# A change to a kernel

A Trainium2 kernel in Tile. Each change is traced through the code before it is run; then its result is given, and at the end why.

## The inputs

From the reference program:

~~~python
D_MODEL = 1024
BATCH = 1
SEQ = 1024
DEPTH = 1
CHUNK = 64
A_HEADS = 8
A_DK = 128
A_DV = 128
A_CONV = 4
A_W = A_HEADS * A_DV
B_HEADS = 16
B_DH = 64
B_W = B_HEADS * B_DH
B_PREV_CHUNKS = 8
B_MAX_REL = 256
B_REL_SIZE = CHUNK - 1 + B_MAX_REL + 1
D_FF = 2816
FFN_CONV = 3
N_BRANCHES = 2
IN_SPLITS = (3 * A_W, 4 * A_W, 4 * A_W + A_HEADS, 4 * A_W + 2 * A_HEADS,
             4 * A_W + 2 * A_HEADS + B_W, 4 * A_W + 2 * A_HEADS + 2 * B_W,
             4 * A_W + 2 * A_HEADS + 3 * B_W)
IN_COLS = 4 * A_W + 2 * A_HEADS + 3 * B_W + N_BRANCHES * D_MODEL
DEEPNORM_ALPHA = (2.0 * DEPTH) ** 0.25
DEEPNORM_BETA = (8.0 * DEPTH) ** -0.25
LN_EPS = 1e-5
RMS_EPS = 1e-6
L2_EPS = 1e-6
NEG_INF = -1e30
kernel_name = "hybrid_deltanet_bandattn_convffn_deepnorm_adaln"
_drawn_inputs = setup_inputs
def setup_inputs(seed: int = 0) -> dict:
    key = jax.random.key(seed)
    ks = jax.random.split(key, 24)
    def nrm(k, shape, scale):
        return jax.random.normal(k, shape, jnp.float32) * scale
    L = DEPTH
    x = nrm(ks[0], (BATCH, SEQ, D_MODEL), 1.0)
    c = nrm(ks[1], (BATCH, D_MODEL), 1.0)
    w_ada = nrm(ks[2], (L, D_MODEL, 6 * D_MODEL), D_MODEL ** -0.5)
    b_ada = nrm(ks[3], (L, 6 * D_MODEL), 0.02)
    w_in = nrm(ks[4], (L, D_MODEL, IN_COLS), D_MODEL ** -0.5)
    b_gate = nrm(ks[5], (L, N_BRANCHES * D_MODEL), 0.1)
    conv_a = nrm(ks[6], (L, A_CONV, 3 * A_W), A_CONV ** -0.5)
    a_log = jnp.log(jax.random.uniform(ks[7], (L, A_HEADS), jnp.float32, minval=1.0, maxval=16.0))
    dt = jnp.exp(jax.random.uniform(ks[8], (L, A_HEADS), jnp.float32,
                                    minval=math.log(1e-3), maxval=math.log(1e-1)))
    dt_bias = dt + jnp.log(-jnp.expm1(-dt))
    norm_a = 1.0 + nrm(ks[9], (L, A_DV), 0.05)
    rel_bias = nrm(ks[10], (L, B_HEADS, B_REL_SIZE), 0.2)
    w_branch_a = nrm(ks[11], (L, A_W, D_MODEL), A_W ** -0.5)
    w_branch_b = nrm(ks[12], (L, B_W, D_MODEL), B_W ** -0.5)
    w_o = nrm(ks[13], (L, D_MODEL, D_MODEL), DEEPNORM_BETA * D_MODEL ** -0.5)
    ln1_g = 1.0 + nrm(ks[14], (L, D_MODEL), 0.05)
    ln1_b = nrm(ks[15], (L, D_MODEL), 0.02)
    w_up = nrm(ks[16], (L, D_MODEL, 2 * D_FF), D_MODEL ** -0.5)
    conv_ffn = nrm(ks[17], (L, FFN_CONV, 2 * D_FF), FFN_CONV ** -0.5)
    b_conv_ffn = nrm(ks[18], (L, 2 * D_FF), 0.02)
    w_down = nrm(ks[19], (L, D_FF, D_MODEL), DEEPNORM_BETA * D_FF ** -0.5)
    ln2_g = 1.0 + nrm(ks[20], (L, D_MODEL), 0.05)
    ln2_b = nrm(ks[21], (L, D_MODEL), 0.02)
    return {"x": x, "c": c, "w_ada": w_ada, "b_ada": b_ada, "w_in": w_in, "b_gate": b_gate,
            "conv_a": conv_a, "a_log": a_log, "dt_bias": dt_bias, "norm_a": norm_a,
            "rel_bias": rel_bias, "w_branch_a": w_branch_a, "w_branch_b": w_branch_b, "w_o": w_o,
            "ln1_g": ln1_g, "ln1_b": ln1_b, "w_up": w_up, "conv_ffn": conv_ffn,
            "b_conv_ffn": b_conv_ffn, "w_down": w_down, "ln2_g": ln2_g, "ln2_b": ln2_b}
def setup_inputs(seed=0):
    import zlib
    import numpy as np
    out = dict(_drawn_inputs(seed))
    spreads = {}
    factors = {'b_ada': 3.365,
     'b_gate': 8.0,
     'norm_a': 6.548,
     'rel_bias': 8.0,
     'ln1_b': 2.762,
     'b_conv_ffn': 8.0,
     'ln2_b': 2.756}
    for name, (base, spread) in spreads.items():
        noise = np.random.default_rng([zlib.crc32(name.encode()), seed]).standard_normal(out[name].shape)
        drawn = base * np.exp(spread * noise) if base else spread * noise
        out[name] = __import__('jax').numpy.asarray(drawn.astype(out[name].dtype))
    for name, factor in factors.items():
        out[name] = (out[name] * factor).astype(out[name].dtype)
    return out
~~~

## The kernel

This version passes the check below. Parts that the changes do not touch are left out, as marked.

~~~python
import math
from contextlib import ExitStack, contextmanager, nullcontext
import concourse.bass as bass
import concourse.tile as tile
from concourse import mybir
from concourse.masks import make_identity
from concourse._compat import with_exitstack
F32 = mybir.dt.float32
F32R = mybir.dt.float32r
AF = mybir.ActivationFunctionType
ALU = mybir.AluOpType
AX = mybir.AxisListType
PSUM = bass.MemoryType.PSUM
DRAM = bass.MemoryType.DRAM
P = 128
S = 1024
D = 1024
NK = 8
NT = 8
HA = 8
# ... lines 21 to 27 left out
PC = 2000
NB = {}
RB = 3
WB = 3
LAG0 = 2
# ... lines 33 to 39 stand in the diff
PO = ((1, 5, 2, 3, 7, 6, 4), (1, 5, 2, 3, 7, 6, 4))
ED = ((4,0),(5,0),(5,1),(6,0))
MS = 6
HEAD0 = 8
FILL = (120, 124, 100, 112, 125, 130, 140, 110)
# ... lines 45 to 49 left out
_T, _E0, _E1 = ([f"{n}{i}" for i in range(m)] for n, m in (("T", 4), ("A", 7), ("B", 7)))
def _at(group, step_, n, first=0):
    return tuple((group, first + step_ * i) for i in range(n))
OB = (*_T, *_E0[0::2], *_E1[0:4], *_at("GO", 1024, 4))
MA = (_E1[5], _E1[6], _E0[1], "SA", _E0[3], "GT", _E0[5], "SB")
AT = {
    "wa": (*_E1[0:6], _T[2], _T[3]), "xj": tuple(_E0[2:7]), "h32": (_E1[6], "SA"), "wab": (_E0[0],),
    "acc0": _at("G", 256, 2, 2048), "acc1": _at("G", 512, 2), "v0": _at("G", 128, 4, 2816), "rab": _at("G", 0, 1, 3328), "abt": _at("G", 0, 1, 1024),
    "bb": _at("G", 0, 1, 3456), "mc": _at("G", 2, 4, 3472), "work": ("FT",),
    "tri": _at("C", 0, 1), "tt0": _at("C", 0, 1, 256),
    "hbg": _at("C", 0, 1, 512), "beta": _at("C", 0, 1, 528), "gc": _at("C", 0, 1, 592),
    "eg": _at("C", 0, 1, 656), "al": _at("C", 0, 1, 720), "dtb": _at("C", 0, 1, 728),
    "one": _at("C", 0, 1, 736),
    "tmp": tuple(_T), "dT": _at("G", 0, 1), "fa": _at("G", 0, 1, 1024), "dd": _at("G", 0, 1, 2048),
    "xt": _at("G", 0, 1, 3072), "zd": _at("G", 0, 1, 3584),
    "ft": _at("F", 256, 2), "pr": _at("F", 256, 2, 512), "gt": _at("GG", 512, 2),
    "vn": _at("V", 128, 3), "sn": _at("V", 128, 3, 384), "jk": _at("V", 0, 1, 768),
    **{n: (_E0[i], _E1[i]) for i, n in enumerate(("y0", "y1", "am", "at", "kd", "vs", "sz"))},
# ... lines 68 to 79 stand in the diff
    "h2": _at("GL", 0, 1, 3072),
    "t2": ("T0", "T1", "T2", "T3"), "t3": ("A0", "A2", "A4", "A6"), "t4": ("B5", "B6", "A1", "A3"),
    "t2f": (*_at("TE", 512, 2), *_at("TO", 512, 2)),
    "t3f": (*_at("UE", 512, 2), *_at("UO", 512, 2)),
    "wop": ("W3", "W4", "W5", "W6", "W7", "W8", "FT", "B4", "SA"),
    "wop0": ("W3", "W4", "W5", "W6", "W7", "W8", "SA"), "wr": ("W0", "W1", "W2", "GT"),
    "ws": _at("S", 512, 2), "u": _at("U", 512, 2), "cc": ("B0", "B1", "B2"),
    "yy": ("B3", ("GF", 0), ("GF", 1024)), "c5": _at("GF", 512, 2, 2048), "u2": _at("GF", 512, 2, 3072),
    "dop": ("A0", "A2", "A4", "A6", "T0", "T1", "T2", "T3", "W3", "W4", "W5", "W6", "W7", "W8", "FT", "B4",
            *_at("L", 1024, 8)),
    "dwr": ("W0", "W1", "W2", "B5", "B6"), "dgr": (*_at("GR", 512, 2), *_at("GS", 512, 2)),
    "gfb": ("B2",), "gb2": ("B0", "B1"), "gb1": ("SA", "B3"), "sq": ("A1", "A3"),
    "acc": _at("ACC", 1024, 8), "xr": _at("XR", 1024, 4),
}
RINGS = {"d": (0, 1, 2), "c": (3, 4), "m": (5, 6), "i": (7,), "px": (3,), "pm": (4,),
         "qkv": (0, 1), "s": (5, 6, 2), "pt": (3, 4), "po": (7,),
         "a": (0, 1), "b": (5, 6, 2), "mod": (7,),
         "wo": (0, 1, 3, 4), "t": (5, 6), "X": (2, 7), "Z": (0, 3), "Y": (1, 4), "V": (5, 6),
         "dn": (2, 0, 1, 5, 4, 6, 7, 3)}
class Pool:
    def __init__(self, pool, bufs):
        self.pool, self.bufs, self.count = pool, bufs, {}
    def tile(self, shape, dtype, *, tag, name, bufs=None):
        n = bufs or self.bufs
        i = self.count.get(tag, 0)
# ... lines 105 to 117 left out
):
    nc = tc.nc
    PE, DVE, ACT, POOL, SP = nc.tensor, nc.vector, nc.scalar, nc.gpsimd, nc.sync
# ... lines 121 to 124 left out
        if key in dbg:
# ... lines 126 to 128 left out
    class Chain:
        def __init__(self, engine, ins):
            self.engine, self.ins = engine, ins
        def __getattr__(self, op):
            def call(*args, **kw):
                with tc.issue_after(self.ins) if self.ins else nullcontext():
                    r = getattr(self.engine, op)(*args, **kw)
                self.ins = r.ins
                return r
            return call
    def split(h, l, src, he, le):
        if he is ACT or isinstance(he, Chain):
            he.copy(h, src)
        else:
            he.tensor_copy(h, src)
        return le.tensor_tensor(l, src, f(h), ALU.subtract).ins
    def load_split(h, l, src, he, le, a=1, cuts=1):
        raw = W.tile([P, 1024], F32, tag="raw", bufs=RB, name=nm("raw"))
# ... lines 147 to 153 stand in the diff
    def kview(w, c0, n):
        return w[:, c0:c0 + n].rearrange("(k p) n -> p k n", p=P)
    x2, out2 = x[0], out[0]
    w_ada2, w_in2 = w_ada[0], w_in[0]
    w_up2, w_down2, w_o2 = w_up[0], w_down[0], w_o[0]
    wbr = (w_branch_a[0], w_branch_b[0])
    cst = ctx.enter_context(pool("cst"))
    scr = ctx.enter_context(pool("scr", space=DRAM))
    oa_d = scr.tile([NK, P, S], F32, tag="oa_d", name="oa_d")
# ... lines 163 to 170 left out
    ident = cst.tile([P, P], F32, tag="ident", name="ident")
    make_identity(nc, ident)
    mhalf = cst.tile([P, 2 * NT], F32, tag="mhalf", name="mhalf")
    POOL.memset(mhalf, -0.5)
# ... lines 175 to 182 left out
    def nm(s):
        uid[0] += 1
        return f"{s}_{uid[0]}"
    W = ctx.enter_context(pool("W"))
# ... lines 187 to 191 left out
    turn, groups = {}, {}
    def group(key, slot, n, dtype=F32):
        if slot in ("hh", "hl"):
            groups[key] = hpool.tile([P, n], dtype, tag=slot, name=nm(slot))
        else:
            groups[key] = place(slot, [P, n], dtype, slot)
    def place(at, shape, dtype, name):
        if isinstance(at, str):
            if at[0] == "W":
                i = int(at[1:])
                return W.pool.tile(shape, dtype, tag=f"{('raw', 'wh', 'wl')[i // 3]}_{i % 3}", name=nm(name), bufs=1)
            return slots.tile(shape, dtype, tag=at, name=nm(name))
        v = groups[at[0]][:, at[1]:at[1] + math.prod(shape[1:])]
        if len(shape) == 3:
            v = v.rearrange("p (a b) -> p a b", a=shape[1])
        elif len(shape) == 4:
            v = v.rearrange("p (a b c) -> p a b c", a=shape[1], b=shape[2])
        return v
    def step(ring, seq):
        i = turn.get(ring, 0)
        turn[ring] = i + 1
        return seq[i % len(seq)]
    def ring(key, shape, dtype=F32):
        return place(step(key, AT[key]), shape, dtype, key)
    def pbank(name, ring_):
        b = step("ps_" + ring_, RINGS[ring_])
        return banks.tile([P, 512], F32, tag=f"b{b}", name=name, bufs=1)
    def mtile(name, tag="m"):
# ... lines 220 to 226 stand in the diff
        return (wh.rearrange("p (a b) -> p a b", a=a), wl.rearrange("p (a b) -> p a b", a=a))
    def mm_fm(ps, w, rh, rl, n, ks=range(NK)):
        wh, wl = w
        for k in ks:
            for a, r in ((wh, rh), (wh, rl), (wl, rh)):
                i = PE.matmul(ps, a[:, k, :], r[k][:, 512 * n:512 * n + 512],
                              start=(k == 0 and a is wh and r is rh),
                              stop=(k == NK - 1 and a is wl))
# ... lines 235 to 237 left out
    group("C", "SB", 1024)
    group("G", "G", 4096)
    tri = ring("tri", [P, P])
    POOL.memset(tri, 1.0)
    POOL.affine_select(out=tri, in_=tri, pattern=[[1, P]], compare_op=ALU.is_ge,
                       fill=0.0, base=0, channel_multiplier=-1)
    tt0 = ring("tt0", [P, 8, 32])
    POOL.memset(tt0, 0.0)
    for q in range(4):
        sl = tt0[32 * q:32 * q + 32]
        POOL.affine_select(out=sl, in_=sl, pattern=[[-1, 8], [1, 32]],
# ... lines 249 to 252 left out
    def vectors(o, group, eng=SP):
        v = ring("v0", [P, P])
        r = 0
        for s_ in group:
            n = s_.shape[0]
            eng.dma_start(v[r:r + n, :], s_)
            r += n
        pv = pbank(nm("pv"), "px")
        PE.transpose(pv[:, :r], v[:r, :], ident[:r, :r])
        ACT.copy(vt[:, o:o + r], pv[:, :r])
# ... lines 263 to 273 left out
    DVE.reciprocal(csil, csil)
# ... lines 275 to 279 left out
    pmods = pbank("pmods", "pm")
    accs, mark0 = {}, {}
    def ab_weights():
        raw = ring("rab", [P, NK, 16])
        SP.dma_start(raw, kview(w_in2, 4 * D, 16))
        wab = ring("wab", [P, NK, 32], F32R)
        split(wab[:, :, 0:16], wab[:, :, 16:32], raw, DVE, DVE)
# ... lines 287 to 292 left out
    def ada_cols(j, n):
# ... lines 294 to 301 left out
        with tc.issue_after(mark0["acc"]) if mark0 else nullcontext():
# ... lines 303 to 329 left out
    for j in range(NK):
# ... lines 331 to 333 left out
        cs = ring("mc", [P, 2])
# ... lines 335 to 337 left out
        for n in range(2):
            N = slice(512 * n, 512 * n + 512)
# ... lines 340 to 366 left out
    for n in range(2):
        N = slice(512 * n, 512 * n + 512)
# ... lines 369 to 422 left out
    dt_, dd = ring("dT", [P, NT, P]), ring("dd", [P, NT, P])
# ... lines 424 to 426 left out
    B = [slice(32 * i, 32 * i + 32) for i in range(4)]
    def big(name):
        return ring(name if name in ("y0", "y1", "am", "at", "kd", "vs", "sz") else "tmp", [P, NT, P])
# ... lines 430 to 435 left out
    def rsq(v, key, n=NT):
        r_ = sm("r" + key, n)
# ... lines 438 to 447 left out
    lane = Lane()
# ... lines 449 to 455 left out
    def halves(name, col0, use, ready=None):
        w = None if ready else wblock(kview(w_in2, col0, P), NK)
        for n in range(2):
            ps = ready[n] if ready else dhalf(nm(name))
            if not ready:
                yield from project(ps, w, n)
            use(n, slice(512 * n, 512 * n + 512), ps)
    class Conv:
        def __init__(self, h, m):
            self.ti = m * NK + h
            self.ready = pend.pop("qkv"[m], None) if h == 0 else None
            self.w = None if self.ready else wblock(kview(w_in2, self.ti * P, P), NK)
            self.y = big(f"y{m}")
            self.tail = sm("tail", 3)
        def half(self, n):
            N, ti, tail, yf = slice(512 * n, 512 * n + 512), self.ti, self.tail, flat(self.y)
            ps = self.ready[n] if self.ready else dhalf(nm("pqkv"))
            if not self.ready:
# ... lines 474 to 489 left out
    def sumsq(dst, src, junk=None):
        if junk is None:
            junk = ring("jk", [P, P])
        return ACT.activation(junk, src, AF.Square, accum_out=dst)
    def decay(h, c):
# ... lines 495 to 497 left out
        mm = c["mm"] = big("mm")
        with ExitStack() as st:
            for i in cs[0]["mid"] if h == 2 else ():
                st.enter_context(tc.issue_after(i))
            DVE.tensor_tensor(mm, gb, gc[:, h, :].unsqueeze(2).to_broadcast([P, NT, P]),
                              ALU.subtract)
            ACT.activation(flat(mm), flat(mm), AF.Abs)
            ACT.activation(flat(mm), flat(mm), AF.Exp, scale=-1.0)
# ... lines 506 to 508 left out
    def keys(h, c, g):
        kT, kd, ss = c["kT"], c["kd"], c["ss"]
        pk = mbank("pk")
        for t in range(4):
            lane.transpose(pk[:, t, :], kT[:, 4 * g + t, :], ident)
        for t in range(4):
            u = 4 * g + t
            sq = sumsq(ss[:, u:u + 1], pk[:, t, :])
        for t in range(4):
            u = 4 * g + t
            kk = DVE.tensor_scalar(kd[:, u, :], pk[:, t, :], c["mm"][:, u, P - 1:P], None, ALU.mult)
        c["keys"] = kk.ins, sq.ins
    def rates(h, c):
# ... lines 522 to 526 left out
        bkk = c["bkk"] = sm("bkk")
        DVE.tensor_tensor(bkk, bk, rk, ALU.mult)
        nbe = c["nbe"] = sm("nbe")
        DVE.scalar_tensor_tensor(nbe, bkk, -1.0, eg[:, h, :], ALU.mult, ALU.mult)
    def gram(h, c, g):
        kT, am = c["kT"], c["am"]
        pk = mbank("pkk")
        for t in range(4):
            lane.matmul(pk[:, t, :], kT[:, 4 * g + t, :], kT[:, 4 * g + t, :],
# ... lines 536 to 543 stand in the diff
        for b in range(4):
            SP.dma_start(fa_d[b].rearrange("t i j -> i t j"),
                         am[32 * b:32 * b + 32, :, 32 * b:32 * b + 32])
        fa = c["fa"] = ring("fa", [P, 32, 32])
        for q in range(4):
            SP.dma_start(fa[32 * q:32 * q + 32].rearrange("p i j -> p (i j)"),
                         fa_d.rearrange("b t i j -> (b t) (i j)"))
        POOL.memset(fa.rearrange("p i j -> p (i j)")[:, 0:1024:33], -1.0)
        POOL.memset(am[0:64, :, 64:P], 0.0)
        POOL.tensor_tensor(mm, mm, tri.unsqueeze(1).to_broadcast([P, NT, P]), ALU.mult)
    def scores(h, c, g):
        G = slice(4 * g, 4 * g + 4)
        pk = mbank("pkq")
        for t in range(4):
            lane.matmul(pk[:, t, :], c["kT"][:, 4 * g + t, :], c["qT"][:, 4 * g + t, :],
                        start=True, stop=True)
        DVE.tensor_tensor(c["at"][:, G, :], pk, c["mm"][:, G, :], ALU.mult)
    def queries(h, c, g):
        pk = mbank("pq")
        for t in range(4):
            lane.transpose(pk[:, t, :], c["qT"][:, 4 * g + t, :], ident)
        for t in range(4):
            u = NT + 4 * g + t
            sumsq(c["ss"][:, u:u + 1], pk[:, t, :], pk[:, t, :])
    def values(h, c, g):
        pv = mbank("pv")
        for t in range(4):
            lane.transpose(pv[:, t, :], c["vT"][:, 4 * g + t, :], ident)
# ... lines 572 to 574 left out
    def feed(h, n_gates, mods):
        c = cs[h]
# ... lines 577 to 583 left out
        keys(h, c, 0)
        yield 2
        yield from q.half(1)
        keys(h, c, 1)
        yield 2
        rates(h, c)
# ... lines 590 to 596 stand in the diff
            gram(h, c, g)
            yield 4
        blocks_out(h, c)
        if h == 0:
            for key in ("kT", "qT"):
# ... lines 602 to 605 left out
        c["at"] = big("at")
# ... lines 607 to 609 left out
        c["sz"], szw = big("sz"), wblock(kview(w_in2, 3 * D + h * P, P), NK)
        for n in range(2):
            ps = dhalf(nm("pz"))
            yield from project(ps, szw, n)
            ACT.activation(flat(c["sz"])[:, 512 * n:512 * n + 512], ps, AF.Silu)
            if n == 0:
# ... lines 616 to 620 left out
                POOL.tensor_tensor(flat(c["qT"]), flat(c["qT"]), flat(c["gb"]), ALU.mult)
# ... lines 622 to 625 left out
        run(mod)
        for i in range(n_gates + 1):
# ... lines 628 to 630 left out
            if i < n_gates:
                yield from gate_block(next(gates))
    def stage_solve(h, c):
        fa = c["fa"]
        ft = ring("ft", [P, 8, 32])
        POOL.tensor_copy(ft, tt0)
        for i in range(1, 32):
            pr = ring("pr", [P, 8, 32])
            DVE.tensor_tensor(pr[:, :, 0:i + 1], ft[:, :, 0:i + 1],
                              fa[:, i:i + 1, 0:i + 1].to_broadcast([P, 8, i + 1]), ALU.mult)
            DVE.tensor_reduce(ft[:, :, i:i + 1], pr[:, :, 0:i + 1], AX.X, ALU.add, negate=True)
        fr = c["fr"] = ring("pr", [P, 8, 32])
# ... lines 643 to 658 stand in the diff
    def stage_inverse(h, c):
        am = c["am"]
        B0, B1, B2, B3 = B
        lo_, hi_ = slice(0, 64), slice(64, P)
        def ibank(name, n):
            return mtile(nm(name), "i")[:, 0:NT * n].rearrange("p (t d) -> p t d", t=NT)
        px_ = ibank("pxt", 64)
        for u in range(NT):
            for i, j, o in ((B0, B1, slice(0, 32)), (B2, B3, slice(32, 64))):
                lane.matmul(px_[i, u, o], am[:, u, i], dt_[:, u, j], start=True, stop=True)
        ACT.activation(xt[B0, :, 0:32], px_[B0, :, 0:32], AF.Copy, scale=-1.0)
        ACT.activation(xt[B2, :, 32:64], px_[B2, :, 32:64], AF.Copy, scale=-1.0)
        for b in (B2, B3):
            POOL.tensor_copy(am[b, :, b], dt_[b, :, b])
        POOL.memset(am[B1, :, B0], 0.0)
        POOL.memset(am[B3, :, B2], 0.0)
        for b in (B0, B1):
            POOL.tensor_copy(am[b, :, b], dt_[b, :, b])
        yield
        py = ibank("py", 32)
        for u in range(NT):
# ... lines 680 to 687 stand in the diff
        def pairs(name):
            return mtile(nm(name), "i")[:, 0:256].rearrange("p (t d) -> p t d", d=64)
        pz = pairs("pzz")
        for u in range(NT):
            lane.matmul(pz[sides[u % 2], u // 2], am[:, u, lo_], am[:, u, hi_], start=True, stop=True)
        for i in range(2):
            ACT.activation(zd[lo_, i::2], pz[sides[i]], AF.Copy, scale=-1.0)
        POOL.memset(am[hi_, :, lo_], 0.0)
        yield
        pT = pairs("pT")
        for u in range(NT):
            lane.matmul(pT[sides[u % 2], u // 2], dd[:, u, lo_], zd[:, u], start=True, stop=True)
        ACT.copy(am[lo_, 0::2, hi_], pT[lo_])
        DVE.tensor_copy(am[lo_, 1::2, hi_], pT[hi_])
        yield
    def stage_chain(h, c):
        kT, qT, kd, vs, am, at = (c[k] for k in ("kT", "qT", "kd", "vs", "am", "at"))
        st_ = None
        so = c["so"] = sm("so")
        for t in range(NT):
            if t:
                pks = mtile(nm("pks"), "c")
                lane.matmul(pks[:, 0:P], kT[:, t, :], st_, start=True, stop=True)
# ... lines 711 to 713 left out
            pv = mtile(nm("pvn"), "c")
            lane.matmul(pv[:, 0:P], am[:, t, :], vs[:, t, :], start=True, stop=True)
            vn = ring("vn", [P, P])
            n_ = ACT.copy(vn, pv[:, 0:P])
            if t:
                c["mid" if t == 3 else "end"] = u_.ins, n_.ins
            yield
            if t < NT - 1:
                pu = mtile(nm("pu"), "c")
                lane.matmul(pu[:, 0:P], kd[:, t, :], vn, start=True, stop=True)
# ... lines 724 to 729 left out
            po = mtile(nm("po"), "c")
            lane.matmul(po[:, 0:P], at[:, t, :], vn, start=True, stop=(t == 0))
            if t:
                lane.matmul(po[:, 0:P], qT[:, t, :], st_, start=False, stop=True)
            ACT.copy(at[:, t, :], po[:, 0:P])
            sumsq(so[:, t:t + 1], po[:, 0:P], po[:, 0:P])
            st_ = sn
            yield
    def stage_out(h, c):
        at, sz, so = c["at"], c["sz"], c["so"]
# ... lines 740 to 746 stand in the diff
            for t in range(4):
                lane.transpose(pt_[:, t, :], at[:, 4 * g + t, :], ident)
            szg = flat(sz)[:, 512 * g:512 * g + 512]
            DVE.scalar_tensor_tensor(szg, flat(pt_), col("norm", 0), szg,
                                     ALU.mult, ALU.mult)
            yield
        with tc.issue_after(SP.dma_start(oa_d[h], flat(sz)).ins):
# ... lines 754 to 760 left out
    def qk_out(i, N, ps, key):
# ... lines 762 to 765 left out
        else:
            ACT.copy(hi, ps)
            DVE.tensor_tensor(lo, ps, f(hi), ALU.subtract)
        for u, t_ in enumerate((hi, lo)):
# ... lines 770 to 780 left out
    def mod_rows(cb, key="gt"):
        C = slice(2 * D + 512 * cb, 2 * D + 512 * cb + 512)
        acc = ring(key, [P, 512])
        for k0 in range(0, NK, 2):
            rv = W.tile([P, 2, 512], F32, tag="raw", bufs=RB, name=nm("raw"))
# ... lines 786 to 793 left out
        pr_ = mtile(nm("pmod"), "i")
        lane.matmul(pr_, ones, acc, start=True, stop=True)
        row = ring(key, [P, 512])[0:1, :]
        SP.dma_start(row, b_ada[:, C])
        DVE.tensor_tensor(row, row, pr_[0:1, :], ALU.add)
        SP.dma_start(mod_d[:, 512 * cb:512 * cb + 512], row)
    cs = [{} for _ in range(HA)]
# ... lines 801 to 804 left out
    def wave(stream, offset):
        with tc.high_priority(offset=offset):
            return next(stream, "end") != "end"
    run(gate_block(0))
    run(feed(0, G0, ()))
    lane.pinned = True
    older = None
    for h in range(HA - 1):
        fill, done = feed(h + 1, GA[h], (h - 1,) if h else ()), 0
        total = 4 * 48 + 48 * GA[h] + 32 + 4
        if older is None:
            waves = []
        else:
            waves = [(older, OUT0), (older, OUT0 + OUTS), (older, OUT0 + 2 * OUTS)]
        inv, chain = stage_inverse(h, cs[h]), stage_chain(h, cs[h])
        i0 = INV0 if h else INV00
        waves = [(stage_blocks(h, cs[h]), 0)] + waves if h else [(stage_blocks(h, cs[h]), i0 - 22)]
        waves += [(inv, i0 + INVS * i) for i in range(4)]
        c0 = i0 + 4 * INVS
        gaps = [WB0 if i % 3 == 0 else WA for i in range(22)]
        pos = [sum(gaps[:i]) for i in range(23)]
        waves += [(chain, c0 + (total - TAIL0 - c0) * p / pos[-1]) for p in pos]
        for stream, at_ in waves:
            while done < at_:
                done += next(fill, total)
# ... lines 830 to 832 left out
        if older is not None:
# ... lines 834 to 836 left out
        older = stage_out(h, cs[h])
    oah, oal = hh, hl
    oahk = [oah[:, k, :] for k in range(NK)]
    oalk = [oal[:, k, :] for k in range(NK)]
    vts, ma, keys_low, wb0 = {}, {}, [], []
    class Head:
        def __init__(self, h):
            self.h, self.p, self.e = h, h // 2, h % 2
            self.qs, self.kh = ring("qs", [P, S], F32R), ring("kh", [P, S], F32R)
            if h < 2:
                keys_low.append(ring("kl", [P, S], F32R))
                POOL.memset(f(keys_low[h][64:P, :]), 0.0)
            self.kl = keys_low[h % 2]
            self.bt = None
        def queries(self, N, src):
            qs = self.qs
            ACT.activation(qs[0:64, N], src, AF.Copy, scale=0.125)
            DVE.scalar_tensor_tensor(qs[64:P, N], src, 0.125, f(qs[0:64, N]), ALU.mult, ALU.subtract)
        def keys(self, N, src, at):
            kh, kl = self.kh, self.kl
            ACT.copy(kh[at:at + 64, N], src)
            SP.dma_start(f(kh[64 - at:P - at, N]), f(kh[at:at + 64, N]))
            DVE.tensor_tensor(kl[0:64, N], src, f(kh[at:at + 64, N]), ALU.subtract)
        def load(self):
            E = slice(64 * self.e, 64 * self.e + 64)
            q, k = self.p, NK + self.p
            for dst, u, i in ((self.qs[0:64], 0, q), (self.kh[0:64], 0, k), (self.qs[64:P], 1, q),
                              (self.kh[64:P], 0, k), (self.kl[0:64], 1, k)):
                SP.dma_start(f(dst), qk_d[u][i][E])
# ... lines 866 to 876 left out
    def first_pair(key):
        def load():
            return wblock(kview(w_in2, Q0 + (key == "k") * D, P), NK, cuts=2)
        def body(w):
            for n in range(2):
                N = slice(512 * n, 512 * n + 512)
                ps = pbank(nm("pqk"), "qkv")
                if n == 0:
                    mod = mod_rows(6 + (key == "k"))
                    next(mod)
                yield from project(ps, w, n)
                if n == 1:
                    run(mod)
                for e in range(2):
                    if key == "q":
                        head(e).queries(N, ps[64 * e:64 * e + 64, :])
                    else:
                        head(e).keys(N, ps[64 * e:64 * e + 64, :], 64 * e)
        return load, body, True, -1
    def late(i, last_=False):
        def body(w):
            for n in range(2):
                ps = pbank(nm("pqk"), "qkv")
                for u, _ in enumerate(project(ps, w, n)):
# ... lines 901 to 907 stand in the diff
    def v_proj(g):
        def load():
            return [wblock(w_in2[4 * P * i:4 * P * i + 4 * P,
                                 Q0 + 2 * D + 256 * g:Q0 + 2 * D + 256 * g + 256].rearrange(
                                     "(k p) n -> p k n", p=P), 4, cuts=2) for i in range(2)]
        def body(w):
            for t in range(NT):
                ps = pbank(nm("pv"), "qkv")
                for k in range(NK):
                    wh, wl = w[k // 4]
                    for r, a in ((hh, wh), (hh, wl), (hl, wh)):
                        lane.matmul(ps[:, 0:256], r[:, k, t * P:t * P + P], a[:, k % 4, :],
                                    start=(k == 0 and r is hh and a is wh),
                                    stop=(k == NK - 1 and r is hl))
# ... lines 922 to 925 left out
                for q in range(2):
                    dst = vts[2 * g + q][t // 4][:, t % 4]
                    src = ps[:, P * q:P * q + P].rearrange("p (e d) -> p e d", e=2)
                    ACT.copy(dst[:, :, 0:64], src)
                    DVE.tensor_tensor(dst[:, :, 64:P], src, f(dst[:, :, 0:64]), ALU.subtract)
        return load, body
    def branch_a(j):
        def body(w):
            ma[j] = place(MA[j], [P, S], F32, "ma")
            if j == 7:
                wb0.append(wblock(kview(wbr[1], 0, P), NK))
            for n in range(2):
                N = slice(512 * n, 512 * n + 512)
                ps = pbank(nm("pbr"), "a")
                yield from project(ps, w, n)
                gt_ = ma[j][:, N]
                SP.dma_start(gt_, gates_d[j][:, N])
# ... lines 943 to 949 stand in the diff
        def load(i):
            while i < len(items) and i not in ws:
                ws[i] = items[i][0]()
                if items[i][2]:
                    return
                i += 1
            while i in ws and not items[i][2]:
                i += 1
        load(0)
        for i, (_, body, units, after) in enumerate(items):
            if units:
                load(i + 1)
            while group_no[0] < after:
                yield None
            yield from body(ws.pop(i))
    obs, sums, due = {}, {}, {}
# ... lines 966 to 979 stand in the diff
            SP.dma_start(r_[64 * e:64 * e + 64, :],
                         rs_d[key[0], key[1], 4 * e:4 * e + 4].rearrange("(o t) q -> o (t q)", o=1).partition_broadcast(64).rearrange("p o s -> p (o s)"))
    def finish_part(key):
        p, n = key
        H = slice(512 * n, 512 * n + 512)
        POOL.tensor_tensor(obs[p][:, H], obs[p][:, H], due.pop(key), ALU.mult)
        SP.dma_start(ob_d[p][:, H], obs[p][:, H])
        if "ob" in dbg:
# ... lines 988 to 994 stand in the diff
            n = len(both)
            self.at = {(j, t): 2 * i + t - t0 for i, j in enumerate(both) for t in self.ts}
            if n == 4:
                self.at.update({b: 8 + i for i, b in enumerate(one)})
                self.parts = [[(j, t) for j in both] for t in self.ts] + [one]
            elif n == 3:
                self.at[one[0]] = 7
                self.parts = [[(j, t0) for j in both], [(j, t0 + 1) for j in both] + one]
            else:
                self.at[one[0]] = 2
                self.parts = [[(both[0], t0), (both[0], t0 + 1), one[0]]]
        def scores(self):
            res = []
            for t in self.ts:
# ... lines 1009 to 1012 left out
        def score(self, t, n, nb, i):
            hd = self.hd
            cw, c0, j0 = n // nb, 640 - n, max(0, t - 4)
            if i == 0:
                self.sb[t] = (ring("sb", [P, 640]), ring("mx", [P, 2]))
            sb, mx = self.sb[t]
            ps = pbank(nm("ps"), "s")
            for kk in (hd.kh, hd.kl):
                lane.matmul(ps[:, 0:cw], hd.qs[:, t * P:t * P + P],
                            kk[:, j0 * P + i * cw:j0 * P + (i + 1) * cw],
                            start=(kk is hd.kh), stop=(kk is hd.kl))
            DVE.tensor_tensor_reduce(
                sb[:, i * cw:(i + 1) * cw], ps[:, 0:cw], hd.bt[:, c0 + i * cw:c0 + (i + 1) * cw], -1.0,
                3.0e38 if i == 0 else mx[:, 0:1], ALU.add, ALU.min, mx[:, i:i + 1])
            if i == nb - 1:
                ACT.activation(sb[:, 0:n], sb[:, 0:n], AF.Exp, bias=mx[:, nb - 1:nb], scale=-1.0,
                               accum_out=total_of(hd, t))
        def turns(self):
            return [lambda i=i: self.turn(i) for i in range(len(self.parts))]
        def turn(self, i):
# ... lines 1033 to 1039 stand in the diff
            at = [self.at[b] for b in bl]
            if at[0] >= 8:
                self.extra = [ring(k, [P, 2, P], F32R) for k in ("phx", "plx")]
                ph, pl = self.extra
                B = slice(0, 2)
            else:
                ph, pl = self.pieces
# ... lines 1047 to 1064 stand in the diff
                src = self.pieces if i < 8 else self.extra
                i %= 8
                pm = [v[:, i:i + n, :].rearrange("p b q -> p (b q)") for v in src]
                w = vts[p][j // 4][:, j % 4, e, :]
                q0, end = (t - t0) * P, ji == len(todo) - 1
                for pi in ((0, 1), (1, 0))[end]:
                    m = 64 if pi else P
                    lane.matmul(po[0:m, q0:q0 + n * P], w[:, 0:m], pm[pi], start=(ji == 0 and pi == 0),
                                stop=(end and pi == 0))
            a0, b0 = 64 * e, 64 - 64 * e
            tmp = ring("ot", [P, 256])
            N = slice(P * t0, P * t0 + 256)
            ACT.copy(tmp[a0:a0 + 64, :], po[b0:b0 + 64, 0:256])
            DVE.tensor_tensor(obs[p][a0:a0 + 64, N], po[a0:a0 + 64, 0:256], tmp[a0:a0 + 64, :], ALU.add)
    def vals(g):
# ... lines 1080 to 1086 stand in the diff
        while done < x:
            u = next(fill, 1e9)
            if u is None:
                return
            done += u
    h, total = HA - 1, 4 * 48 + 100
    turn["ps_qkv"] = 1 if turn["ps_d"] % 3 == 1 else 0
    group("MX", "ST", 52)
    waves = [(stage_blocks(h, cs[h]), 0)] + [(older, OUT0 + OUTS * i) for i in range(3)]
    inv, chain, last = stage_inverse(h, cs[h]), stage_chain(h, cs[h]), stage_out(h, cs[h])
    waves += [(inv, INV0 + INVS * i) for i in range(4)]
    c0 = INV0 + 4 * INVS
    waves += [(chain, c0 + (total - TAIL0 - c0) * p / pos[-1]) for p in pos]
    ready = {}
    def begin(g):
        ready[g] = Group(head(0), 2 * g)
        for s_ in ready[g].scores():
            s_()
    starts = {len(waves) - 8: 0, len(waves) - 4: 1}
# ... lines 1106 to 1113 stand in the diff
                corner = place(o, [P, 640], F32, "bt")
                POOL.memset(corner[0:64, 576:640], NEG)
# ... lines 1116 to 1121 stand in the diff
    for stream in (older, chain):
        while wave(stream, PC):
            pass
    fill_to(total)
    group("LQ", "SA", 1024)
    group("X", _E1[4], 1024, F32R)
    now = ready[0]
# ... lines 1129 to 1131 left out
    for g in range(8 * NK):
        h, q = divmod(g, 4)
        p, e = divmod(h, 2)
        then = None
        if g + 1 < 8 * NK:
            h1, q1 = divmod(g + 1, 4)
# ... lines 1138 to 1147 stand in the diff
                seq.insert(0, head(h + 1).load)
        if g == 0:
            seq = [head(1).bias, T[0], lambda: fill_to(done + 4), lambda: wave(last, PC), lambda: fill_to(done + 4),
                   lambda: wave(last, PC), lambda: wave(last, PC), lambda: fill_to(done + 4)]
        for key in [k for k in due if g >= min(8 * k[0] + 8 + 2 * k[1], 8 * NK - 1)]:
# ... lines 1153 to 1156 left out
        for i, w in enumerate(seq):
            w()
            if w is owed or owed is None:
                group_no[0] = g
            fill_to(start_ + FILL[p] * share * (i + 1) / len(seq))
        owed, past, now = now.output, now, then
    owed()
    for key in list(due):
        finish_part(key)
    group_no[0] = 8 * NK
    lane.pinned = False
    group("GO", "G", 4096, F32R)
    group("M", _E1[4], 1024)
    group("GB", "FT", 1024)
    group("ST", "ST", 52)
    obh, obl = ([place(o, [P, S], F32R, "ob") for o in OB[i::2]] for i in range(2))
# ... lines 1173 to 1177 left out
    for j in range(NK):
        w = wblock(kview(wbr[1], j * P, P), NK) if j else wb0[0]
        for n in range(2):
            N = slice(512 * n, 512 * n + 512)
            ps = pbank(nm("pbr"), "b")
# ... lines 1183 to 1186 left out
            POOL.tensor_tensor(gt_, gt_, ma[j][:, N], ALU.add)
# ... lines 1188 to 1191 left out
        if j % 2 == 1 or j == NK - 1:
            for k in ([j // 2] if j < NK - 1 else range(3, NK)):
                at_ = MA[2 * k:2 * k + 2] if k < 4 else OB[2 * k - 8:2 * k - 6]
                a, b = (place(o, [P, D], F32R, "wo") for o in at_)
                load_split(a, b, w_o2[k * P:k * P + P, :], ACT, DVE)
# ... lines 1197 to 1202 left out
    def stats(halves):
        st_ = ring("st", [P, 2, 6])
        for i, v in enumerate(halves):
# ... lines 1206 to 1208 left out
        mark["stats"] = DVE.tensor_scalar(mv[:, 2:3], mv[:, 1:2], LN_EPS, None, ALU.add).ins
        mark["pow"] = POOL.tensor_tensor(mv[:, 2:3], mv[:, 2:3], mhalf[:, 0:1], ALU.pow).ins
        return mv
    def norm(r, n_out, cuts):
        mv = stats([r[:, 0:512], r[:, 512:1024]])
        mark["norm"] = DVE.scalar_tensor_tensor(mv[:, 3:4], mv[:, 0:1], -1.0, mv[:, 2:3],
                                                ALU.mult, ALU.mult).ins
        for N in cuts:
            mark["rows"] = ACT.activation(n_out[:, N], r[:, N], AF.Identity, bias=mv[:, 3:4], scale=mv[:, 2:3]).ins
    group("GL", "G", 4096)
    gtb = bcast("gtb", mod_d[:, 0:D])
    DVE.tensor_scalar(gtb, gtb, 0.5, None, ALU.mult)
    def mix(t):
        ps = [pbank(nm("pwo"), "wo") for _ in range(2)]
        for n_, k in [(n, k) for n in ((0,), (1,)) for k in range(NK)] if t >= MS else [((0, 1), k) for k in range(NK)]:
            for a, b in ((mh, 0), (mh, 1), (ml, 0)):
                for n in n_:
                    PE.matmul(ps[n], a[:, t, k, :], wo[k][b][:, 512 * n:512 * n + 512],
                              start=(k == 0 and a is mh and b == 0),
# ... lines 1228 to 1241 left out
    for key, slot in (("TE", "FT"), ("TO", "B4"), ("UE", "B1"), ("UO", "B2")):
# ... lines 1243 to 1257 left out
    for t in range(NT):
# ... lines 1259 to 1263 left out
        for n in range(2):
            N = slice(512 * n, 512 * n + 512)
# ... lines 1266 to 1287 left out
    NP = 22
# ... lines 1289 to 1301 left out
        for t0, a in ((0, 0), (0, 1), (2, 0), (2, 1)):
# ... lines 1303 to 1316 left out
    class Up:
# ... lines 1318 to 1323 left out
        def sums(self, two, dve=DVE):
# ... lines 1325 to 1356 left out
        def product(self, m):
            bank = {1: "X", 2: "X", 5: "Z", 3: "Z", 7: "V", 4: "V", 6: "Y"}[m]
# ... lines 1359 to 1371 left out
        def row(self, m):
# ... lines 1373 to 1433 left out
    dve.ins = mark["norm"]
# ... lines 1435 to 1440 left out
        for h, l, src in parts:
            act.copy(h, src)
        for h, l, src in parts:
# ... lines 1444 to 1500 left out
    HEAD, TAIL = ((2, 2), (4, 1)), (4, 8)
    for h in range(2):
        end = NP - TAIL[h]
# ... lines 1504 to 1531 left out
        def scaled(i, n, dve):
# ... lines 1533 to 1610 left out
~~~

## The check

Each version is built for the chip and then run in the instruction-level simulator with its race detector on. The run must end, and the outputs must be finite and agree with the reference within bounds. A version can fail by a data race, a semaphore race, a deadlock, NaN or inf, wrong values, a read of memory that it has not written, or a refusal by the build. The simulator fills memory that was never written with NaN and refuses most reads of bytes that still belong to an earlier tile. Tile gives a tile its slot at its first write; tiles of one tag take their slots in the order in which the code first writes them, while other ready work may be reordered; a deadlock over slots is found when the kernel is built. The race detector takes semaphore waits and drains, with what follows from them, as order. Queue order serves between TensorE's matmuls and transposes, except in the row-tile case below; on another engine it does not order a compute instruction's write after an earlier compute instruction's read, whatever the distance. It also counts as data races, when nothing orders them, two engines on one PSUM bank and 32-partition quadrant, reads included; two matmuls from different row tiles of one tiling mode into one bank and quadrant; and two Pool instructions in which different Q7 cores both read or both write the same 16 partitions, the cores being counted from each operand's start partition. A wait on an engine's compute instruction covers its earlier compute instructions. Most reads of SBUF or PSUM bytes last written under another tensor's name are refused, padding included.

## Change 1, to the kernel above

~~~diff
--- before.py
+++ after.py
@@ -33,7 +33,7 @@
 PTR = 0
 G0 = 3
 GA = (3, 2, 2, 2, 2, 2, 1)
-INV0, INV00, INVS, OUT0, OUTS, TAIL0 = 38,180,14,14,8,10
+INV0, INV00, INVS, OUT0, OUTS, TAIL0 = 38,188,14,14,8,10
 WA, WB0 = 9, 10
 EP = (4,12)
 OL = (1,3,5)
@@ -68,12 +68,12 @@
     "smss": _at("SM", 16, 2), "smtail": _at("SM", 4, 2, 32),
     **{"sm" + n: _at("SM", 8, 2, 40 + 16 * i)
        for i, n in enumerate(("egl", "kss", "rk", "bk", "bkk", "nbe", "eq", "so", "ro"))},
-    "v": (*_T, _E1[5], _E1[6]), "qs": (_E0[0], _E0[1], "GT"), "kh": (_E0[3], _E0[2]),
+    "v": (*_T, _E1[5], _E1[6]), "qs": (_E0[1], _E0[0]), "kh": (_E0[3], _E0[2]),
     "kl": (_E0[5], _E0[4]), "ob": ("SB", _E0[6]), "ph": (_E1[0], _E1[2]), "pl": (_E1[1], _E1[3]),
     "phx": _at("X", 512, 2), "plx": _at("X", 512, 2, 256),
     "bt": _at("GA", 640, 2), "sb": _at("GA", 640, 4, 1280), "lq": _at("LQ", 256, 4), "lq0": _at("FA", 256, 3),
     "ot": (("FA", 512),), "mx": _at("MX", 2, 8),
-    "rall": (("FA", 0),), "row": (("FA", 768),), "rcs": (("FA", 896),), "rc": _at("FA", 32, 4, 896),
+    "rall": (("FA", 0),), "row": (("FA", 768),), "rcs": _at("GX", 128, 2), "rc": (("GX", 0), ("GX", 128), ("GX", 32), ("GX", 160)),
     "gb": _at("GB", 512, 2), "macc": _at("M", 0, 1),
     "st": _at("ST", 12, 2), "mv": _at("ST", 4, 4, 36), "gtb": (_E1[0],),
     "r": (_E1[3], ("GL", 0)), "x1": _at("GL", 1024, 2, 1024),
@@ -147,7 +147,7 @@
         SP.dma_start(raw.rearrange("p (a b) -> p a b", a=a) if a > 1 else raw, src)
         if cuts == 1:
             return split(h, l, raw, he, le)
-        he.copy(h, raw)
+        (he.copy if he is ACT else he.tensor_copy)(h, raw)
         for i in range(cuts):
             N = slice(1024 // cuts * i, 1024 // cuts * (i + 1))
             le.tensor_tensor(l[:, N], raw[:, N], f(h[:, N]), ALU.subtract)
@@ -220,7 +220,7 @@
         return pbank(name, tag)
     def dhalf(name):
         return pbank(name, "d")
-    def wblock(src, a, he=ACT, le=POOL, cuts=1):
+    def wblock(src, a, he=ACT, le=POOL, cuts=2):
         wh = W.tile([P, 1024], F32R, tag="wh", bufs=WB, name=nm("wh"))
         wl = W.tile([P, 1024], F32R, tag="wl", bufs=WB, name=nm("wl"))
         load_split(wh, wl, src, he, le, a, cuts)
@@ -536,8 +536,8 @@
                         start=True, stop=True)
         for t in range(4):
             u = 4 * g + t
-            DVE.scalar_tensor_tensor(am[:, u, :], pk[:, t, :], c["bkk"][:, u:u + 1],
-                                     c["mm"][:, u, :], ALU.mult, ALU.mult)
+            c["ready"] = DVE.scalar_tensor_tensor(am[:, u, :], pk[:, t, :], c["bkk"][:, u:u + 1],
+                                                  c["mm"][:, u, :], ALU.mult, ALU.mult).ins
     def blocks_out(h, c):
         am, mm = c["am"], c["mm"]
         fa_d = scr.tile([4, NT, 32, 32], F32, tag="fa_d", bufs=2, name=nm("fa_d"))
@@ -590,7 +590,8 @@
         v = Conv(h, 2)
         c["vT"] = v.y
         mod = mod_rows(mods[0]) if mods else iter(())
-        next(mod, None)
+        with tc.issue_after(cs[h - 2]["scaled"]) if mods else nullcontext():
+            next(mod, None)
         yield from v.half(0)
         c["am"] = big("am")
         for g in range(2):
@@ -643,16 +644,16 @@
         DVE.transpose(fr.rearrange("p c j -> p (c j)"), ft.rearrange("p c j -> p (c j)"))
     def stage_blocks(h, c):
         fr = c["fr"]
-        dve, act = cs[h - 1]["end"] if h else cs[1]["keys"]
-        with tc.issue_after(dve), tc.issue_after(act):
-            for b in (1, 3, 0, 2):
-                for q in range(4):
-                    dst = dd[B[b], :, 32 * b + 8 * q:32 * b + 8 * q + 8]
-                    s_ = fr[B[q], :, 8 * b:8 * b + 8].rearrange("p c t -> p t c")
+        for b in (1, 3, 0, 2):
+            for q in range(4):
+                dst = dd[B[b], :, 32 * b + 8 * q:32 * b + 8 * q + 8]
+                s_ = fr[B[q], :, 8 * b:8 * b + 8].rearrange("p c t -> p t c")
+                with nullcontext() if h else tc.issue_after(cs[1]["ready"]), tc.issue_after(cs[1]["keys"][1]):
                     if q % 2:
                         ACT.copy(dst, s_)
                     else:
                         DVE.tensor_copy(dst, s_)
+        with tc.issue_after(cs[h - 1]["end"][0] if h else cs[1]["ready"]):
             for b in (1, 3, 0, 2):
                 DVE.transpose(dt_[B[b], :, B[b]], dd[B[b], :, B[b]])
         yield
@@ -680,8 +681,9 @@
             lane.matmul(py[B2, u, :], dd[:, u, B2], xt[:, u, 32:64], start=True, stop=True)
             lane.matmul(py[B0, u, :], dd[:, u, B0], xt[:, u, 0:32], start=True, stop=True)
             lane.matmul(py[B1, u, :], xt[:, u, 0:32], dd[:, u, B0], start=True, stop=True)
-        DVE.tensor_copy(am[B2, :, B3], py[B2])
-        DVE.tensor_copy(dd[B1, :, B0], py[B1])
+        copy = DVE.tensor_copy if h else ACT.copy
+        copy(am[B2, :, B3], py[B2])
+        copy(dd[B1, :, B0], py[B1])
         ACT.copy(am[B0, :, B1], py[B0])
         yield
         sides = (lo_, hi_)
@@ -740,7 +742,7 @@
         DVE.scalar_tensor_tensor(so, so, 1.0 / P, c["eq"], ALU.mult, ALU.add)
         ro = rsq(so, "o")
         for t in range(NT):
-            DVE.tensor_scalar(at[:, t, :], at[:, t, :], ro[:, t:t + 1], None, ALU.mult)
+            c["scaled"] = DVE.tensor_scalar(at[:, t, :], at[:, t, :], ro[:, t:t + 1], None, ALU.mult).ins
         yield
         for g in range(2):
             pt_ = mbank("pt", "c")
@@ -901,7 +903,7 @@
                     yield 1
                     if last_ and n and u % 3 == 2:
                         k = u // 3
-                        load_split(oahk[k], oalk[k], oa_d[k], ACT, POOL if k in OL else DVE, cuts=2)
+                        load_split(oahk[k], oalk[k], oa_d[k], *((POOL, POOL) if k > 2 else (ACT, DVE)), cuts=2)
                 for c in (0, 256):
                     qk_out(i, slice(512 * n + c, 512 * n + c + 256), ps[:, c:c + 256], "lq" if "LQ" in groups else "lq0")
         return lambda: wblock(kview(w_in2, Q0 + i * P, P), NK, cuts=2), body, True, -1
@@ -943,7 +945,7 @@
                 DVE.scalar_tensor_tensor(gt_, gt_, 1.0, ps, ALU.add, ALU.mult)
             for k in {5: (0, 1, 2), 6: (3, 4, 5), 7: (6, 7)}.get(j, ()):
                 load_split(obh[k], obl[k], ob_d[k], ACT, DVE)
-        return lambda: wblock(kview(wbr[0], j * P, P), NK, cuts=2), body
+        return lambda: wblock(kview(wbr[0], j * P, P), NK, le=DVE if j == 1 else POOL, cuts=2), body
     group_no = [-1]
     def fills(items):
         ws = {}
@@ -966,14 +968,14 @@
     def total_of(hd, t):
         key = hd.p, t // 4
         if key not in sums:
-            sums[key] = (turn.get("rc", 0) % 4, ring("rc", [P, 8]))
+            sums[key] = (hd.p % 2, ring("rc", [P, 8]))
         u = 4 * hd.e + t % 4
         return sums[key][1][:, u:u + 1]
     def spread(key, bank):
-        i, rc = sums[key]
-        lane.transpose(bank, rcs, ident)
+        i = sums[key][0]
+        lane.transpose(bank, rcs[key[1]], ident)
         row = ring("row", [P, P])[0:8, :]
-        DVE.reciprocal(row, bank[32 * i:32 * i + 8, :])
+        ACT.copy(row, bank[32 * i:32 * i + 8, :])
         SP.dma_start(rs_d[key[0], key[1]], row)
         r_ = due[key] = ring("rall", [P, 512])
         for e in range(2):
@@ -988,7 +990,7 @@
             SP.dma_start(dbg["ob"][p * P:p * P + P, H], obs[p][:, H])
     class Group:
         def __init__(self, hd, t0):
-            self.hd, self.ts, self.sb = hd, (t0, t0 + 1), {}
+            self.hd, self.ts, self.sb, self.turned = hd, (t0, t0 + 1), {}, None
             both = list(range(max(0, t0 - 3), t0 + 1))
             one = [(j, t) for t in self.ts for j in range(max(0, t - 4), t + 1) if j not in both]
             self.both, self.one = both, one
@@ -1033,7 +1035,11 @@
             if i == 0:
                 self.pieces = [ring(k, [P, 8, P], F32R) for k in ("ph", "pl")]
             bl = self.parts[i]
-            pp = pbank(nm("pp"), "pt").rearrange("p (b q) -> p b q", b=4)[:, 0:len(bl), :]
+            whole = pbank(nm("pp"), "pt").rearrange("p (b q) -> p b q", b=4)
+            pp = whole[:, 0:len(bl), :]
+            if self.turned and len(bl) < 4:
+                spread(self.turned, whole[:, 3, :])
+                self.turned = None
             for q, (j, t) in enumerate(bl):
                 o = (j - max(0, t - 4)) * P
                 lane.transpose(pp[:, q, :], self.sb[t][0][:, o:o + P], ident)
@@ -1047,18 +1053,12 @@
                 B = slice(at[0], at[-1] + 1, at[1] - at[0])
             ACT.copy(ph[:, B, :], pp)
             DVE.tensor_tensor(pl[:, B, :], pp, f(ph[:, B, :]), ALU.subtract)
-        def bank(self):
-            if not hasattr(self, "po"):
-                self.po = pbank(nm("po"), "po")
-            return self.po
-        def spread(self):
-            spread((self.hd.p, self.ts[0] // 4), self.bank()[:, 384:512])
         def output(self):
             hd, t0 = self.hd, self.ts[0]
             p, e = hd.p, hd.e
             if p not in obs:
                 obs[p] = ring("ob", [P, S])
-            po = self.bank()
+            po = pbank(nm("po"), "po")
             todo = [(j, t0, 2) for j in self.both] + [(j, t, 1) for j, t in self.one]
             for ji, (j, t, n) in enumerate(todo):
                 i = self.at[j, t]
@@ -1080,7 +1080,7 @@
         return *v_proj(g), True, 16 * g - 8 if g else -1
     items = [first_pair("q"), first_pair("k"), vals(0), late(1), late(9), late(2), late(10), late(3), vals(1), late(11),
              late(5), vals(2), late(13), late(6), late(14), vals(3), late(7), late(15, True)]
-    items += [(*branch_a(j), True, a) for j, a in enumerate((49, 49, 55, 55, 59, 59, 59, 59))]
+    items += [(*branch_a(j), True, a) for j, a in enumerate((49, 49, 60, 60, 60, 60, 60, 60))]
     fill, done = fills(items), 0
     def fill_to(x):
         nonlocal done
@@ -1106,8 +1106,6 @@
     for i, (stream, at_) in enumerate(waves):
         if i == 1:
             group("FA", "FT", 1024)
-            rcs = place(AT["rcs"][0], [P, P], F32, "rcs")
-            POOL.memset(rcs, 0.0)
         if i == 8:
             group("GA", "G", 4096)
             for o in AT["bt"]:
@@ -1116,6 +1114,11 @@
                 POOL.memset(corner[64:P, 0:64], NEG)
             head(0).bias()
         fill_to(at_)
+        if i == len(waves) - 9:
+            group("GX", "GT", 1024)
+            rcs = [place(o, [P, P], F32, "rcs") for o in AT["rcs"]]
+            for r_ in rcs:
+                POOL.memset(r_, 0.0)
         wave(stream, PC)
         if i in starts:
             begin(starts[i])
@@ -1138,10 +1141,13 @@
             then = ready.pop(g + 1, None) or Group(head(h1), 2 * q1)
         T, sc = now.turns(), then.scores() if then and g else []
         seq = [T[0], *sc[:1], *([owed] if owed else []), *sc[1:2], *T[1:2], *sc[2:], *T[2:]]
-        if g > 1 and past.hd.e and past.ts[0] % 4 == 2:
-            seq.insert(1, past.spread)
+        if g and past.hd.e and past.ts[0] % 4 == 2:
+            now.turned = (past.hd.p, past.ts[0] // 4)
+            rc = sums[now.turned][1]
+            DVE.reciprocal(rc, rc)
         if g == 8 * NK - 1:
-            seq.insert(2, now.spread)
+            seq.insert(2, lambda key=(NK - 1, 1): (DVE.reciprocal(sums[key][1], sums[key][1]),
+                                                   spread(key, pbank(nm("pp"), "pt")[:, 0:P])))
         if q == 0 and h < HB - 1:
             seq.insert(0, head(h + 1).bias)
             if h:
~~~

### Trace

**Step 1. The diff, hunk by hunk.**
- `INV00` goes 180 to 188: later waves for head 0.
- AT: `qs` drops from three slots to two (`A1`, `A0`). `rcs` and `rc` move from FA 896 to a group `GX`, with two [P,128] blocks.
- `load_split` with cuts uses `tensor_copy` unless `he is ACT`; `wblock` defaults to `cuts=2`.
- `gram` records `c["ready"]`; `feed` puts the first part of `mod_rows` after `cs[h - 2]["scaled"]`; `stage_out` records `scaled`.
- `stage_blocks` has different issue edges; `stage_inverse` makes two copies on ACT for head 0.
- `late` splits `oa` for k > 2 on POOL; `branch_a(1)` uses DVE for its low part; the `after` values become 49, 49, 60 and so on.
- Softmax sums: reciprocal in place before the transpose; the transpose lands in the fourth quarter of a `pt` bank, for the last key in the first; `rcs` is placed at wave `len(waves) - 9`.

**Step 2. Do the new issue edges point at existing instructions?**
`feed(h + 1, GA[h], (h - 1,) if h else ())` has mods only for heads H >= 2, and then needs `cs[H - 2]["scaled"]`. In that loop trip `older` is `stage_out(H - 2)`, first run at `OUT0` = 14 units. `scaled` is set before that first `yield`. The feed passes whole projections for keys and queries before `v`, far past 14. For H = 2 the older stage is head 0; for H = 7 it is head 5. The edge goes backwards in code order and joins DVE to DVE, so it makes no cycle.

For head 0, `stage_blocks` is placed at 188 - 22 = 166 and needs `cs[1]["ready"]`. Head 1's two earlier projections cost about 96 units, small yields 4, and `v.half(0)` about 24. The two grams then add 4 each, so both have run near 130. Some lines of `feed` are left out, but about 35 units of margin remain. `keys` is set earlier still. The expression parses as two context managers, the first being conditional. For h >= 1 it uses `cs[1]["keys"][1]`, an old ACT instruction, and `cs[h - 1]["end"][0]`, set by the chain of the previous trip. Dropping the other edges removes queue preferences; data waits on `dd` come from Tile's tracking.

**Step 3. Operands of the changed copies.**
`ACT.copy` reads `py[B2]` and `py[B1]`, PSUM fp32, at start partitions 64 and 32, and writes SBUF. ScalarE may read PSUM. `POOL.tensor_copy(h, raw)` has SBUF on both sides, so GpSimd's lack of a PSUM port is not touched. Its partitions start at 0 on both operands, so each core stays on its own 16. The low half subtracts `f(h)`, so the pair sums to `raw` whatever the rounding of `h`.

Could `wblock`'s new default send a `Chain` into `he.tensor_copy`? Every printed `wblock` call leaves `he=ACT`, which takes `he.copy`; calls in lines left out cannot be judged. `l[:, N]` slices a 2-D [P,1024] tile in halves 0:512 and 512:1024, so the coverage is whole.

**Step 4. Two `qs` slots.**
Head 0 takes A1, head 1 A0, head 14 A1, head 15 A0. Is a slot refilled while its old head is still to be read? At q = 0 of head h, `head(h + 1).load` is inserted; it overwrites head h-1. The last scores of head h-1 belong to group 4h-1 and were emitted as `then` scores in trip 4h-2. The remaining `owed` output reads `pieces` and `vts`, not `qs`. `kh` already alternates over two slots in the same trips. `MA[2]` is A1: head 14 ends with group 59, and `branch_a(2)` now waits for `group_no` 60.

**Step 5. Slot GT, now holding GX until the end.**
Before: `mod_rows` uses `gt` views of `GG`, whose slot is set in lines left out. Its last uses are items `first_pair` q and k, 48 units each, done at unit 96. There are 31 waves, and wave 22 is chain position 14. `c0` is 94, so it lies near 94 + 188 × 0.63, about 213. GX is therefore made after those uses. `begin(0)` runs at index 23, so `rc` has its group and its zeros first.

After: `MA[5]` is GT, and GX is read until trip 63. If `branch_a(5)` first wrote GT inside the loop, its DMA would wait for a release that needs a later transpose: a deadlock if pinned PE work in between depends on that DMA. Does it get that far? Items 2, 3 and 4 may start only from group 60 and cost 48 each, 144 in all, plus 24 before the first DMA. `FILL[7]` is 110 for the pair. The setting of `start_` is left out, so a carried debt cannot be excluded by that sum alone. However, `branch_a(5)` ends with `load_split(obh[k], ...)`, and `obh` is bound only after the loop, which shows the order the items are meant to take. On the printed budget, item 5 comes after the loop, where GX is finished.

**Step 6. Indices of the sums.**
Keys appear as (0,0), (0,1), (1,0), (1,1), giving GX 0, 128, 32, 160. `rcs[key[1]]` starts at 0 or 128, and `hd.p % 2` gives row offset 0 or 32. So the rows `32 * i:32 * i + 8` are the right eight, for (7,1) as well: column 160, block 1, i = 1. All 128 columns were zeroed by `POOL.memset`, and the eight sums are written before `DVE.reciprocal(rc, rc)`. The inverted block thus holds finite numbers, and the transpose meets no inf.

**Step 7. When the spread runs.**
After t0 = 2 the next group has t0 = 4, n = 4 and `one` = (0,4), (5,5): two entries, so quarter 3 of the bank is free in turn 2. After t0 = 6 comes t0 = 0 of the next head: three entries, and again quarter 3 is free. Key (p,0) spreads at trip 8p+6 and finishes at 8p+8; (p,1) spreads in the sequence of 8p+8, after `finish_part` has popped (p,0), so the single `rall` is not overwritten early. At 63, (7,0) is finished first; the lambda handles (7,1), whose last Exp calls came in trip 62.

Do the transposes disturb one another in the bank? Each is one complete group on its own columns. The Trainium skill's PSUM page says the start flag clears bits and not data, so earlier quarters survive. ACT and DVE reads of that bank are serialized under Tile, per bank.

**Step 8. Weighing.**
No printed line yields a fault. The riskiest new access is GX in slot GT against `MA[5]`; the `after` of 60 with `FILL[7]` = 110 against 168 units needed closes it, apart from the unseen `start_`. A deadlock there would be the main alternative. The forecast is a pass.

Verdict before the run: it passes the check (chance of passing: 80 in 100).

### Result

The version passed the check.

## Why change 1 passed

A near version produced NaN or inf:

~~~text
NonfiniteError: ob_d_61 has 65536 nan elements, 50%
~~~

From that version to this one:

~~~diff
--- before.py
+++ after.py
@@ -1147,7 +1147,6 @@
             DVE.reciprocal(rc, rc)
         if g == 8 * NK - 1:
-            key = (NK - 1, 1)
-            seq.insert(2, lambda: (DVE.reciprocal(sums[key][1], sums[key][1]),
-                                   spread(key, pbank(nm("pp"), "pt")[:, 0:P])))
+            seq.insert(2, lambda key=(NK - 1, 1): (DVE.reciprocal(sums[key][1], sums[key][1]),
+                                                   spread(key, pbank(nm("pp"), "pt")[:, 0:P])))
         if q == 0 and h < HB - 1:
             seq.insert(0, head(h + 1).bias)
~~~

The easiest place to break is the last softmax sum. The `seq` closures run only after `for key in [k for k in due ...]` has used the name `key`. The line that keeps it right is `lambda key=(NK - 1, 1): ...`, which fixes the value when the lambda is made.

The near version set `key = (NK - 1, 1)` and let the lambda look the name up later. At g = 63, `due` holds (7,0), spread in trip 62, and `min(8*7 + 8, 63)` is 63, so the loop rebinds `key` to (7,0). The lambda then inverts and spreads (7,0) again, and no entry for (7,1) enters `due`. The final `for key in list(due)` finishes (7,0) a second time, and `SP.dma_start(ob_d[p][:, H], obs[p][:, H])` never runs for the second half of p = 7.

The message fits: 65536 is 128 × 512, half of a [128, 1024] slice. It names `ob_d_61` but no p; that the slice read was `ob_d[7]` is likely. The rule is Python's late binding, read from the code; the check states that memory never written holds NaN. In the passing version (7,1) is inverted, spread and finished once.

The trace in hindsight. The forecast was right. 

Step 7 decided it, covering the riskiest lines: "the lambda handles (7,1)". It gave the right order, (7,0) finished first, but did not say that the same loop rebinds `key`, nor that the default argument is what keeps (7,1). Step 6 traced the columns and rows for (7,1) correctly.

Step 2 and step 5 leaned on left-out lines, in `feed` and in the setting of `start_`. The pass settles for the check the doubts about a deadlock over slot GT and about the edge on `cs[1]["ready"]`.

To carry over. When a change defers work in a lambda that uses a loop's variable name, check whether that name is rebound between the lambda's creation and its call, and follow the last key through to the store that writes its half.
